# A change to a kernel

A Trainium2 kernel in raw Bass. Each change is traced through the code before it is run; then its result is given, and at the end why.

## The inputs

From the reference program:

~~~python
D_MODEL = 1024
BATCH = 1
SEQ = 256
DEPTH = 2
GRID_W = 64
CTX_LEN = 256
N_MIXERS = 4
EPS = 1e-6
ROPE_THETA = 10000.0
Q_BLOCK = 128
FNET_GROUPS = 8
FNET_GROUP_DIM = D_MODEL // FNET_GROUPS
DIFF_HEAD_DIM = 64
DIFF_HEADS = D_MODEL // (2 * DIFF_HEAD_DIM)
HGRN_EXPAND = 128
HGRN_HEADS = D_MODEL // HGRN_EXPAND
HGRN_HEAD_V = D_MODEL // HGRN_HEADS
HGRN_FORGET_DIM = HGRN_HEADS * HGRN_EXPAND
HGRN_CHUNK = 64
GQA_HEAD_DIM = 128
GQA_Q_HEADS = D_MODEL // GQA_HEAD_DIM
GQA_KV_HEADS = 2
GQA_GROUP = GQA_Q_HEADS // GQA_KV_HEADS
D_FF = -(-8 * D_MODEL // (3 * 256)) * 256
N_FNET_LAYERS = len(range(0, DEPTH, N_MIXERS))
N_DIFF_LAYERS = len(range(1, DEPTH, N_MIXERS))
N_HGRN_LAYERS = len(range(2, DEPTH, N_MIXERS))
N_GQA_LAYERS = len(range(3, DEPTH, N_MIXERS))
DEPTH_2 = 1
N_META = 16
MLA_HEADS = 8
MLA_NOPE = 128
MLA_ROPE = 64
MLA_V = 128
MLA_Q_RANK = 256
MLA_KV_RANK = 256
MLA_WIDTH = MLA_HEADS * MLA_V
ROPE_BASE = 10000.0
NA_HEADS = 16
NA_HEAD_DIM = 64
def setup_inputs(seed=0):
    out = dict(first_inputs(seed))
    for name, value in second_inputs(seed + 1).items():
        if name != "x":
            out[name + "_2"] = value
    return out
def setup_inputs(seed=0):
    import zlib
    import numpy as np
    out = dict(_drawn_inputs(seed))
    spreads = {}
    factors = {'fnet_b_out': 7.473,
     'diff_q_gain': 8.0,
     'diff_k_gain': 8.0,
     'diff_lambda': 2.975,
     'diff_subln_gain': 5.308,
     'norm_w_2': 5.962,
     'q_lat_norm_w_2': 8.0,
     'kv_lat_norm_w_2': 8.0,
     'mla_qn_w_2': 8.0,
     'mla_qpe_w_2': 8.0,
     'mla_kn_w_2': 8.0,
     'mla_kpe_w_2': 8.0,
     'na_q_norm_w_2': 8.0,
     'na_k_norm_w_2': 8.0,
     'na_meta_bias_2': 3.872}
    for name, (base, spread) in spreads.items():
        noise = np.random.default_rng([zlib.crc32(name.encode()), seed]).standard_normal(out[name].shape)
        drawn = base * np.exp(spread * noise) if base else spread * noise
        out[name] = jnp.asarray(drawn.astype(out[name].dtype))
    for name, factor in factors.items():
        out[name] = (out[name] * factor).astype(out[name].dtype)
    return out
~~~

## The kernel

This version passes the check below. Parts that the changes do not touch are left out, as marked.

~~~python
import math
from contextlib import ExitStack
import numpy as np
import concourse.bass as bass
from concourse import mybir
F32 = mybir.dt.float32
F32R = mybir.dt.float32r
ACT = mybir.ActivationFunctionType
ALU = mybir.AluOpType
AX_X = mybir.AxisListType.X
P = 128
D = 1024
KD = D // P
L = 256
LC = 256
NT = L + LC
GRID_W = 64
ROWS = L // GRID_W
EPS = 1e-6
D_FF = 2816
KF = D_FF // P
DIFF_HEADS = 8
DIFF_DIM = 64
LAM_INIT = 0.8 - 0.6 * math.exp(-0.3 * 1)
N_META = 16
L2 = L + N_META
MLA_HEADS, MLA_NOPE, MLA_ROPE, MLA_V, MLA_RANK = 8, 128, 64, 128, 256
NA_HEADS, NA_DIM, NA_WIN_R, NA_WIN_C = 16, 64, 8, 16
REL_R, REL_C = 2 * NA_WIN_R - 1, 2 * NA_WIN_C - 1
MASKED = -1e30
RAW_SLOTS = 4
SPLIT_SLOTS = 4
AHEAD = SPLIT_SLOTS
SLAB = 2048
HALF = SLAB // 2
IN_QLAT, IN_KVLAT, IN_KPE, IN_GMLA = 0, 256, 512, 576
IN_NAQ, IN_NAK, IN_NAV, IN_GNA = 1600, 2624, 3648, 4672
SLOTS_R = 2 * ROWS - 2
RUN = REL_C * (SLOTS_R - 1) + GRID_W
RUNS_AT = 6400
BIAS_W = N_META + SLOTS_R * GRID_W + N_META
def shape_tables():
# ... lines 43 to 60 left out
    col = np.tile(np.arange(GRID_W, dtype=f32), ROWS)
    ang = np.concatenate([row[:, None] * inv, col[:, None] * inv], -1).astype(f32).T
    ang_d = np.tile(ang, (4, 1))
# ... lines 64 to 66 left out
    ang_m = np.tile(ang, (4, 1))
# ... lines 68 to 74 left out
        "mask": mask, "fold": np.arange(P)[:, None] % 32 == np.arange(8),
        "trig": trig, "dft_c": np.cos(ang_g), "dft_ns": -np.sin(ang_g), "dft_s": np.sin(ang_g),
    }
TABLE_COLS = {"ident": P, "ones": P, "fold": 8, "half": P, "rot": P, "cos_d": L, "sin_d": L, "cos_m": L2, "sin_m": L2,
              "mask": GRID_W, "trig": 2 * L, "dft_c": P, "dft_ns": P, "dft_s": P}
N_KEPT = 10
ROTARY_AT = sum(list(TABLE_COLS.values())[:list(TABLE_COLS).index("cos_d")])
FIRST = 2 * P + 8
KEPT = sum(list(TABLE_COLS.values())[:N_KEPT])
FOURIER = 3 * P + 2 * L
SPAN = 30 + 32
PAR_ROWS = {"norm_gain": 4 * KD, "fnet_b": KD, "norm_w": KD, "q_lat": 2, "kv_lat": 2, "subln": 1, "dq": 1,
            "dk": 1, "qn": 1, "kn": 1, "qpe": 1, "kpe": 1, "naq": 1, "nak": 1, "lam_a": 1, "lam_b": 1,
            "c": KD, "c_ctx": KD}
PAR_AT = {}
for _name, _n in PAR_ROWS.items():
    PAR_AT[_name] = sum(PAR_ROWS[x] for x in list(PAR_ROWS)[:list(PAR_ROWS).index(_name)])
N_PAR = sum(PAR_ROWS.values())
N_ADA = 2 * 6 * KD
def slab_starts():
    stages = [("fnet_out", 4), ("ffn0_in", 22), ("ffn0_out", 11),
              ("diff_k", 4), ("diff_q", 4), ("diff_v", 4), ("diff_out", 4), ("ffn1_in", 22), ("ffn1_out", 11),
              ("kpe", 1), ("lat", 2), ("gmla", 4), ("mix", 8),
              ("gna", 4), ("naq", 4), ("nak", 4), ("out2", 8)]
    at, out = 0, {}
    for name, n in stages:
        out[name] = at
        at += n
    out["end"] = at
    return out
G = slab_starts()
NAV_G = [G["mix"] + 2 * s for s in range(4)]
UQ_G = [G["mix"] + 1, G["mix"] + 3]
UKV_G = [G["mix"] + 5, G["mix"] + 7]
FNET_OUT_Q = [2 * G["fnet_out"] + m for m in range(KD)]
ADA_GROUPS = [dict(at=0, step=8, n=2, slots=("raw0", "raw1", "raw2", "raw3")),
              dict(at=4, step=8, n=2, slots=("free", "ex", "raw2", "raw3")),
              dict(at=16, step=4, n=2, slots=("x0", "x1", "free", "ex")),
              dict(at=24, step=4, n=4, slots=("x0", "x1", "free", "ab0", "ab1", "x0", "x1", "free")),
              dict(at=40, step=4, n=3, slots=("ab0", "ab1", "x0", "x1", "free", "ab0"))]
ADA_SLOTS = ("raw0", "raw1", "raw2", "raw3", "free", "ex", "x0", "x1", "ab0", "ab1")
ADA_SLABS = []
for _g, _group in enumerate(ADA_GROUPS):
    _group.update(first=len(ADA_SLABS), pairs_before=sum(x["n"] for x in ADA_GROUPS[:_g]))
    for _i, _slot in enumerate(_group["slots"]):
        ADA_SLABS.append(dict(group=_g, p=_i // 2, half=_i % 2, slot=_slot,
                              use=sum(x["slot"] == _slot for x in ADA_SLABS)))
    _group["end"] = len(ADA_SLABS)
N_ADA_SLABS = len(ADA_SLABS)
def build(nc, d, out):
    with ExitStack() as ctx:
        def sb(name, shape, dt=F32):
            return ctx.enter_context(nc.sbuf_tensor(name, shape, dt))
        def sem(name):
            return ctx.enter_context(nc.semaphore(name))
        ps = ctx.enter_context(nc.psum_tensor("ps", [P, 8, 512], F32))
        x_lat = sb("x_lat", [P, KD, L])
        x_ctx = sb("x_ctx", [P, KD, LC])
        x_meta = sb("x_meta", [P, KD, N_META])
        HW = L2 + L
        hh = sb("hh", [P, KD, HW], F32R)
        hl = sb("hl", [P, KD, HW], F32R)
        ah = sb("ah", [P, 2, HW], F32R)
        al = sb("al", [P, 2, HW], F32R)
        raw = sb("raw", [P, RAW_SLOTS, SLAB])
        wh = sb("wh", [P, SPLIT_SLOTS, HALF], F32R)
        wl = sb("wl", [P, SPLIT_SLOTS, HALF], F32R)
        big = sb("big", [P, 13824])
        tab = sb("tab", [P, KEPT])
        ex = sb("ex", [P, 2, 2, 512])
        sq = sb("sq", [P, 2, HW])
        rstd = sb("rstd", [P, 2, HW])
        nrm = sb("nrm", [P, 2, HW])
        t1 = sb("t1", [P, L2])
        rows = big[:, 12000:12000 + 2 * P]
        par = sb("par", [P, N_ADA + N_PAR])
        ada = sb("ada", [P, 2, 6 * KD, 2])
        ada_flat = ada[:].rearrange("p l s c -> p (l s) c")
        ada_buf = [big[:, 11264:13312], ex[:].rearrange("p a b c -> p (a b c)")]
# ... lines 154 to 165 left out
        T, at = {}, 0
# ... lines 167 to 169 left out
        def view(at, n, pattern=None, **kw):
            v = big[:, at:at + n]
            return v.rearrange(pattern, **kw) if pattern else v
        xin = view(0, 4096, "p (t d) -> p t d", t=4)
        AB_AT, TRIG_AT = 4096, 8192
# ... lines 175 to 185 left out
        def ada_slot(name):
            if name == "ex":
                v = ex[:].rearrange("p a b c -> p (a b c)")
            elif name[0:3] == "raw":
                v = raw[:, int(name[3]), :]
            else:
                at = {"x0": 0, "x1": SLAB, "ab0": AB_AT, "ab1": AB_AT + SLAB, "free": 11264}[name]
                v = view(at, SLAB)
            return v.rearrange("p (k n) -> p k n", k=4)
# ... lines 195 to 214 left out
        def nv_of(t, at, n):
            if t < 2:
                return nv_real[:, t, at:at + n]
            if at < 512:
                return tab[0:N_META, ROTARY_AT + at:ROTARY_AT + at + n]
            return x_ctx_flat[0:N_META, 6 * L + at - 512:6 * L + at - 512 + n]
        def par_of(name, k=0, n=1):
            at = N_ADA + PAR_AT[name] + k
            return par[:, at:at + n]
# ... lines 224 to 227 left out
        s_adaw = {n: sem(f"ada_slab_landed_{n}") for n in ADA_SLOTS}
        s_adau = sem("ada_slabs_used")
        s_zero = sem("condition_window_zeroed")
        s_tok = sem("token_rstd")
# ... lines 232 to 299 left out
        def positive(eng, s, value):
            if type(value) is int and value <= 0:
                return
            eng.wait_ge(s, value)
        def raw_half(at):
            g, half = divmod(at, 2)
            v = raw[:, g % RAW_SLOTS, :]
            if G["ffn0_out"] <= g < G["ffn0_out"] + 11 or G["ffn1_out"] <= g < G["ffn1_out"] + 11 \
                    or g >= G["out2"]:
                return v[:, half * D:(half + 1) * D], D, 1
            if g == G["kpe"]:
                return v[:, half * 256:(half + 1) * 256], 256, 1
            k, n = (2, 768) if g in UQ_G else (2, 1024) if g in UKV_G else (KD, 256)
            v = v[:, 0:k * n].rearrange("p (k n) -> p k n", k=k)[:, :, half * n // 2:(half + 1) * n // 2]
            return v, k * n // 2, k
        def split_half(which, at):
            _, n, k = raw_half(at)
            v = which[:, at % SPLIT_SLOTS, 0:n]
            return v.rearrange("p (k n) -> p k n", k=k) if k > 1 else v
        def round_half(act, q, at):
            act.wait_ge(landed[at // 2 % RAW_SLOTS], 2 * (q - at) + 16 * (at // 2 // RAW_SLOTS + 1))
            positive(act, used, q - SPLIT_SLOTS + 1)
            nc.scalar.activation(split_half(wh, at), raw_half(at)[0], ACT.Copy).then_inc(rounded, 1)
        def split_low(dve, q, at):
            dve.wait_ge(rounded, q + 1)
            nc.vector.tensor_tensor(split_half(wl, at), raw_half(at)[0], split_half(wh, at).bitcast(F32),
                                    ALU.subtract).then_inc(split, 1)
        def load_slab(sp, g, at, src, k, n):
            positive(sp, split, 2 * (g - RAW_SLOTS + 1))
            sp.dma_start(raw[:, at % RAW_SLOTS, 0:k * n].rearrange("p (k n) -> p k n", k=k),
                         src.rearrange("(k p) n -> p k n", p=P)).then_inc(landed[at % RAW_SLOTS], 16)
        def tile_of(which, at, k, n):
            return which[:, at % SPLIT_SLOTS, 0:k * n].rearrange("p (k n) -> p k n", k=k)
        def product(o, w_hi, w_lo, m_hi, m_lo, first, last, **kw):
            nc.tensor.matmul(o, w_hi, m_hi, start=first, stop=False, **kw)
            nc.tensor.matmul(o, w_hi, m_lo, start=False, stop=False, **kw)
            return nc.tensor.matmul(o, w_lo, m_hi, start=False, stop=last, **kw)
        def round_next(act, q, n=1):
            for h in range(q, q + n):
                if h + AHEAD < 2 * G["end"]:
                    round_half(act, h + AHEAD, h + AHEAD)
        def split_next(dve, q, n=1):
            for h in range(q, q + n):
                if h + AHEAD < 2 * G["end"]:
                    split_low(dve, h + AHEAD, h + AHEAD)
        def mod_parts(layer, n, ctx_too):
            sec = 0 if n == 0 else 3
            parts = [(lambda k: x_lat[:, k, :], 0, L, lambda k: gsc[:, layer, n, k, 0:1],
                      lambda k: ada[:, layer, sec * KD + k, 0:1])]
            if ctx_too:
                parts.append((lambda k: x_ctx[:, k, :], L, LC, lambda k: gsc[:, layer, n, k, 1:2],
                              lambda k: ada[:, layer, sec * KD + k, 1:2]))
            return parts
        NORMS = {
# ... lines 354 to 363 left out
        BASE, SPLIT_BASE, at = {}, {}, 0
        at_s = 0
        for name, (tiles, *_rest) in NORMS.items():
            BASE[name], SPLIT_BASE[name] = at, at_s
            at += tiles
            at_s += tiles if _rest[2] is not None else 0
        ORDER = list(NORMS)
        SUMS = {"ffn0": [(5, 0, NT)], "diff": [(0, 0, NT)], "ffn1": [(7, 0, L)],
                "second": [(0, 0, L2)], "lat": [(7, 0, L), (6, L, HW)]}
        GATHERED = ["ffn0", "diff", "ffn1", "second"]
        N_ADDED = KD - 2
        sq_acc = big[:, 13312:13824]
        def added_before(name, k):
            return GATHERED.index(name) * (N_ADDED - 1) + max(k, 0)
        def norm_square(act, name, k):
# ... lines 379 to 382 left out
            if name in GATHERED and k >= 2:
                act.wait_ge(s_added, added_before(name, max(k - 2, 1)))
            elif k >= 2:
                act.wait_ge(s_sum, b + k - 1)
            at = 0
# ... lines 388 to 391 left out
        def norm_rstd(act, link, name):
            tiles, dim, parts, _, _ = NORMS[name]
            n = sum(p[2] for p in parts)
            act.wait_ge(s_sum, BASE[name] + tiles)
            for bank, a, b in SUMS[name]:
                ins = nc.scalar.activation(rstd[:, 1, a:b], ps[:, bank, 0:b - a], ACT.Ln, bias=eps_c[:, 0:1],
                                           scale=1.0 / dim)
            link(ins)
            nc.scalar.activation(rstd[:, 0, 0:n], rstd[:, 1, 0:n], ACT.Exp, scale=-0.5).then_inc(s_rstd, 1)
        def norm_round(act, name):
            tiles, _, parts, hi, _ = NORMS[name]
            for k in range(tiles):
                act.wait_ge(s_mul, BASE[name] + k + 1)
                at = 0
                for _, off, w, _, shift in parts:
                    ins = nc.scalar.activation(hi[:, k, off:off + w], nrm[:, k % 2, at:at + w], ACT.Identity,
                                               bias=shift(k) if shift else 0.0)
                    at += w
                ins.then_inc(s_hh, 1)
        def norm_act(act, link, name):
            for k in range(NORMS[name][0]):
                norm_square(act, name, k)
            norm_rstd(act, link, name)
            if NORMS[name][3] is not None:
                norm_round(act, name)
        def norm_dve(dve, name):
# ... lines 418 to 421 left out
            def scaled(k):
                if k >= 2:
                    dve.wait_ge(s_h, b + k - 1)
                at = 0
                for src, _, w, scale, _ in parts:
                    ins = nc.vector.scalar_tensor_tensor(out=nrm[:, k % 2, at:at + w], in0=src(k),
                                                         scalar=scale(k), in1=rstd[:, 0, at:at + w],
                                                         op0=ALU.mult, op1=ALU.mult)
                    at += w
                ins.then_inc(s_mul, 1)
            def shifted(k):
                dve.wait_ge(s_mul, b + k + 1)
                if hi is not None:
                    dve.wait_ge(s_hh, sb_ + k + 1)
                at = 0
                for _, off, w, _, shift in parts:
                    src = nrm[:, k % 2, at:at + w]
                    if hi is None:
                        ins = nc.vector.tensor_scalar(h32[:, k, off:off + w], src, shift(k), None, ALU.add)
                    else:
# ... lines 442 to 447 left out
            for k in range(tiles):
                if k + 1 < tiles:
                    scaled(k + 1)
                shifted(k)
        def squares_added(pool, name):
            n = sum(p[2] for p in NORMS[name][2])
            for k in range(1, N_ADDED):
                pool.wait_ge(s_sq, BASE[name] + k + 1)
                if k == 1:
                    positive(pool, s_sum, BASE[name])
                else:
                    pool.wait_ge(s_added, added_before(name, k - 1))
                first = sq[:, 0, 0:n] if k == 1 else sq_acc[:, 0:n]
                nc.gpsimd.tensor_tensor(sq_acc[:, 0:n], first, sq[:, k % 2, 0:n], ALU.add).then_inc(s_added, 1)
# ... lines 462 to 475 left out
        def norm_pe(pe, name):
            for k in range(NORMS[name][0]):
                norm_sum(pe, name, k)
        def unit(kind, q, k, col, cols, width, frees, **kw):
            return dict(kind=kind, q=q, k=k, col=col, cols=cols, w=width, frees=frees, **kw)
        def seg(dst, a, b):
            return (dst, a, b)
        DIFF_UNITS, LAT_UNITS, GATE_UNITS, MLA_UNITS, NA_GATE_UNITS, NA_UNITS = [], [], [], [], [], []
# ... lines 484 to 502 left out
        def query_units(h):
            q = 2 * UQ_G[h // 4] + h // 2 % 2
            return [unit("head", q, 2, h % 2 * hd, P, L, 0, red="ones", dim=128, gain="qn", rope=None,
                         out=[seg(qn[:, h, :], 0, L)], src=0),
                    unit("head", q, 2, h % 2 * hd + P, MLA_ROPE, L, h % 2, red="ones", dim=64, gain="qpe",
                         rope=("cos_m", "sin_m", L), out=[], dst=qp[0:MLA_ROPE, h, :], src=0)]
        def key_value_units(h2):
            q = 2 * UKV_G[h2 // 2] + h2 % 2
            keys = [unit("head", q, 2, j * 256, P, L2, 0, red="ones", dim=128, gain="kn", rope=None,
                         out=[seg(kn[:, 2 * h2 + j, :], 0, L2)], src=L) for j in range(2)]
            values = [unit("token", q, 2, None, 256, P if t < 2 else N_META, int(t == 2), tok=L + t * P, src=L,
                           dst=mv[0:(P if t < 2 else N_META), t, h2 * 256:(h2 + 1) * 256]) for t in range(3)]
            return keys + values
        def na_value_units(s):
            return [unit("token", 2 * NAV_G[s] + 1, KD, 0, 256, P if t < 2 else N_META, 2 * (t == 2), tok=t * P,
                         dst=nv_of(t, s * 256, 256)) for t in range(3)]
# ... lines 519 to 542 left out
        PHASES = [DIFF_UNITS, LAT_UNITS, GATE_UNITS, MLA_UNITS, NA_GATE_UNITS, NA_UNITS]
        n_unit = n_head = n_rope = n_copy = n_mid = 0
        for phase in PHASES:
            for u in phase:
                u["u"] = n_unit
                n_unit += 1
                n_mid += not u["frees"]
                u["mid"] = n_mid
                if u["kind"] == "head":
# ... lines 552 to 559 left out
        ALL_UNITS = [u for phase in PHASES for u in phase]
        ROPED = [u for u in ALL_UNITS if u.get("rope")]
        def unit_out(u):
            bank = u["u"] % 3
            if u["kind"] == "token":
                return ps[0:u["w"], bank, 0:u["cols"]]
            return ps[0:u["cols"], bank, 0:u["w"]]
        def unit_done(eng, u):
            if u["frees"]:
                eng.wait_ge(used, u["q"] + 1)
            else:
                eng.wait_ge(s_unit, u["mid"])
        def unit_start(pe, u, first_of_half):
            if first_of_half:
                pe.wait_ge(split, u["q"] + 1)
            if u["u"] >= 3:
                v = ALL_UNITS[u["u"] - 3]
                if v["kind"] == "head":
                    pe.wait_ge(s_unrm, v["h"] + 1)
                else:
                    pe.wait_ge(s_ucp, v["c"] + 1)
        def unit_tile(u, k):
# ... lines 582 to 586 left out
            if u["kind"] == "token":
                tok = slice(u["tok"], u["tok"] + u["w"])
                if u["col"] is None:
                    def cols(w):
                        return tile_of(w, q, 2, 512)[:, k, :].rearrange("p (h two e) -> p h two e", h=2,
                                                                        two=2)[:, :, 1, :]
                else:
                    def cols(w):
                        at = (q - 1) % SPLIT_SLOTS
                        return w[:, at:at + 2, k * P:(k + 1) * P]
# ... lines 597 to 599 left out
                ins = nc.tensor.matmul(oo, ml[:, k, tok], cols(wh), start=False, stop=last)
            elif q == 2 * G["kpe"] + 1:
                at = q - 1 + k // 4
                m = slice(off, off + u["w"])
# ... lines 604 to 616 left out
        def units_pe(pe, phase, h_base=None, before=0):
            for i in range(len(phase) + 2):
                if i == 0 and h_base is not None:
                    for u in phase[:2]:
                        unit_start(pe, u, True)
                    for k in range(KD):
                        pe.wait_ge(s_h, h_base + k + 1)
                        for u in phase[:2]:
                            unit_tile(u, k)
                elif before <= i < len(phase) and (i > 1 or h_base is None):
                    unit_start(pe, phase[i], i == 0 or phase[i - 1]["q"] != phase[i]["q"])
                    for k in range(phase[i]["k"]):
                        unit_tile(phase[i], k)
# ... lines 630 to 643 left out
        def halves_after(phase, i):
            halves = []
            if 1 <= i <= len(phase) and phase[i - 1]["frees"] == 2:
                halves.append(phase[i - 1]["q"])
            if i < len(phase) and phase[i]["frees"]:
                halves.append(phase[i]["q"] + 1 - phase[i]["frees"])
            return halves
# ... lines 651 to 709 left out
        def chunk_plan(keys):
            return [(a, min(P, keys - a)) for a in range(0, keys, P)]
        ATT = {
            "diff": dict(heads=8, maps=2, keys=NT, scale=DIFF_DIM ** -0.5, pair=1),
            "mla": dict(heads=8, maps=1, keys=L2, scale=(MLA_NOPE + MLA_ROPE) ** -0.5, pair=1),
            "na": dict(heads=8, maps=2, keys=L2, scale=NA_DIM ** -0.5, pair=1),
        }
        step_base = head_base = group_base = map_base = 0
# ... lines 718 to 724 left out
        def scores_of(a, h, t, c):
            q = slice(t * P, (t + 1) * P)
            if a["name"] == "diff":
                r = slice(64 * c, 64 * c + 64)
                return [(dq[r, h, q], dk[r, h, :])]
            return [(qn[:, h, q], kn[:, h, :]), (qp[0:MLA_ROPE, h, q], kp[0:MLA_ROPE, :])]
        def values_of(a, h, j, n):
            v = dv if a["name"] == "diff" else mv
            return v[0:n, j, h * P:(h + 1) * P]
        def turned(a):
            return wT if a["name"] == "diff" else wT3
        def score_bank(a, i, c):
            return (i % 2) * a["maps"] + c
        def o_psum(a, f):
            return ps[:, 6 + f % 2, 0:L]
# ... lines 740 to 776 left out
        def sub_sum(pe, a, h):
            pe.wait_ge(s_osq, h + 1)
            nc.tensor.matmul(ps[:, 6 + h % 2, L:2 * L], T["ones"], sq[:, h % 2, 0:L], start=True,
                             stop=True).then_inc(s_osum, 1)
# ... lines 781 to 822 left out
        def o_out(a, f, which):
            return which[:, f, L2:L2 + L] if a["name"] == "mla" else which[:, f, 0:L]
        def o_round(act, a, f):
            act.wait_ge(s_on, a["g0"] + f + 1)
            nc.scalar.activation(o_out(a, f, hh), nrm[:, f % 2, 0:L], ACT.Copy).then_inc(s_or, 1)
        def o_split(dve, a, f):
            dve.wait_ge(s_or, a["g0"] + f + 1)
            nc.vector.tensor_tensor(o_out(a, f, hl), nrm[:, f % 2, 0:L], o_out(a, f, hh).bitcast(F32),
                                    ALU.subtract).then_inc(s_os, 1)
# ... lines 832 to 834 left out
            def inverse(i):
                dve.wait_ge(s_ex, a["m0"] + (i + 1) * a["maps"])
                return mark(nc.vector.reciprocal(rc[:, i % 2, 0:a["maps"]], sm[:, i % 2, 0:a["maps"]]))
# ... lines 838 to 884 left out
        A_NA = ATT["na"]
        NA_STEPS, NA_S0, NA_M0, NA_G0, NA_H0 = A_NA["steps"], A_NA["s0"], A_NA["m0"], A_NA["g0"], A_NA["h0"]
        def na_max_done(i):
            return NA_S0 + 2 * (i + 1)
# ... lines 889 to 979 left out
        def outproj_part(pe, q, m, ks, n, first_wait):
            pe.wait_ge(split, q + 1)
            for k in ks:
                first_wait(k)
                product(ps[:, m % 4, 0:n], tile_of(wh, q, KD, P)[:, k, :], tile_of(wl, q, KD, P)[:, k, :],
                        hh[:, k, 0:n], hl[:, k, 0:n], k == 0, False)
# ... lines 986 to 1006 left out
        X_OF = {"ffn0": X_FNET, "diff": X_FFN0, "ffn1": X_DIFF, "second": X_FFN1}
# ... lines 1008 to 1011 left out
        def _(sp):
            def load(g, src, k, n):
                load_slab(sp, g, g, src, k, n)
# ... lines 1015 to 1022 left out
            def ada_load(i):
                slab = ADA_SLABS[i]
                group = ADA_GROUPS[slab["group"]]
                before = [j for j in range(i) if ADA_SLABS[j]["slot"] == slab["slot"]]
                if before:
                    sp.wait_ge(s_adau, before[-1] + 1)
                elif slab["slot"] in ("x0", "x1"):
                    sp.wait_ge(s_f1, KD)
                elif slab["slot"] in ("ab0", "ab1"):
                    sp.wait_ge(s_f2, KD)
                elif slab["slot"] == "free":
                    sp.wait_ge(s_turn, 1)
                layer, block = divmod(group["at"] + slab["p"] * group["step"], 6 * KD)
                sp.dma_start(ada_slot(slab["slot"]),
                             d["w_ada"][layer, slab["half"] * 512:(slab["half"] + 1) * 512, block * P:block * P + 512]
                             .rearrange("(k p) n -> p k n", p=P)).then_inc(s_adaw[slab["slot"]], 16)
            def ada_loads(first, end):
                for i in range(first, end):
                    ada_load(i)
            def fnet_load(s):
                load(G["fnet_out"] + s, d["fnet_w_out"][0, :, s * 256:(s + 1) * 256], KD, 256)
            ada_loads(0, 4)
            for s in range(2):
                sp.wait_ge(s_adau, s + 1)
                fnet_load(s)
            ada_loads(4, 10)
            for s in (2, 3):
                sp.wait_ge(s_adau, 4 + s + 1)
                fnet_load(s)
            ada_loads(10, 15)
            def ffn0(i, at):
                g = G["ffn0_in"]
                for j in range(2):
                    load_slab(sp, g + 2 * i + j, at + j, d["ffn_w_in"][0, :, bass.ds(i * 256 + j * D_FF, 256)],
                              KD, 256)
            ffn0(0, G["ffn0_in"])
            ada_loads(15, N_ADA_SLABS)
            with sp.Fori(0, 5) as i:
                for t in range(2):
                    ffn0(2 * i + 1 + t, G["ffn0_in"] + 2 + 2 * t)
            def ffn_out(layer, g, s, at):
                load_slab(sp, g, at, d["ffn_w_out"][layer, bass.ds(s * 256, 256), :], 2, D)
            def ffn_out_all(layer, g0):
                for s in range(3):
                    ffn_out(layer, g0 + s, s, g0 + s)
                with sp.Fori(0, 2) as i:
                    for j in range(4):
                        ffn_out(layer, g0 + 3 + j + i * 4, i * 4 + 3 + j, g0 + 3 + j)
# ... lines 1071 to 1074 left out
            for s in range(4):
                load(G["diff_out"] + s, d["diff_w_out"][0, :, s * 256:(s + 1) * 256], KD, 256)
            def ffn1(i, t, at):
                for j in range(2):
                    load_slab(sp, G["ffn1_in"] + 2 * t + j, at + j,
                              d["ffn_w_in"][1, :, bass.ds(t * 256 + j * D_FF, 256)], KD, 256)
            ffn1(0, 0, G["ffn1_in"])
            with sp.Fori(0, 5) as i:
                for t in range(2):
                    ffn1(i, 2 * i + 1 + t, G["ffn1_in"] + 2 + 2 * t)
            ffn_out_all(1, G["ffn1_out"])
            w_in = d["w_in_2"]
            load(G["kpe"], w_in[0, :, IN_KPE:IN_KPE + MLA_ROPE], KD, MLA_ROPE)
            load(G["lat"], w_in[0, :, IN_QLAT:IN_QLAT + 256], KD, 256)
            load(G["lat"] + 1, w_in[0, :, IN_KVLAT:IN_KVLAT + 256], KD, 256)
            for s in range(4):
                load(G["gmla"] + s, w_in[0, :, IN_GMLA + s * 256:IN_GMLA + (s + 1) * 256], KD, 256)
            for s in range(4):
                load(NAV_G[s], w_in[0, :, IN_NAV + s * 256:IN_NAV + (s + 1) * 256], KD, 256)
                if s < 2:
                    load(UQ_G[s], d["w_uq_2"][0, :, s * 768:(s + 1) * 768], 2, 768)
                else:
                    load(UKV_G[s - 2], d["w_ukv_2"][0, :, (s - 2) * 1024:(s - 1) * 1024], 2, 1024)
            for g, col in ((G["gna"], IN_GNA), (G["naq"], IN_NAQ), (G["nak"], IN_NAK)):
                for s in range(4):
                    load(g + s, w_in[0, :, col + s * 256:col + (s + 1) * 256], KD, 256)
            for s in range(8):
                load(G["out2"] + s, d["w_out_2"][0, s * 256:(s + 1) * 256, :], 2, D)
            for t in range(2):
                sp.wait_ge(s_fo, t + 1)
                sp.wait_ge(s_fov, t + 1)
                sp.dma_start(out[0, t * P:(t + 1) * P, :], big[:, t * D:(t + 1) * D]).then_inc(s_out, 16)
            sp.wait_ge(s_out, 32)
        @block.gpsimd
        def _(pool):
            def modulation(i):
                for h in range(4):
                    if type(i) is int and i == 0:
                        pool.wait_ge(s_x, X_FNET + KD)
                        pool.wait_ge(s_adau, N_ADA_SLABS)
                    else:
                        pool.wait_ge(s_am, i * 32 + (8 * h - 24))
                    pool.dma_start(ada_buf[h // 2][:, h % 2 * 1024:(h % 2 + 1) * 1024]
                                   .rearrange("p (k n) -> p k n", k=4),
                                   d["w_ada"][1, h % 2 * 512:(h % 2 + 1) * 512,
                                              bass.ds(i * 512 + (512 + h // 2 * 256), 256)]
                                   .rearrange("(k p) n -> p k n", p=P)).then_inc(s_adal[h], 16)
            squares_added(pool, "ffn0")
            modulation(0)
            pool.dma_start(tab[:, FIRST:], d["tables"][:, FIRST:]).then_inc(s_tab, 16)
            pool.dma_start(meta_b[:, :], bass.AP(tensor=d["meta_bias"].tensor, offset=0,
                                                 ap=[[0, P], [1, NA_HEADS * N_META]])).then_inc(s_metab, 16)
            with pool.Fori(1, 11) as i:
                modulation(i)
            pool.wait_ge(s_metab, 16)
            pool.wait_ge(s_tab, 16)
            for name in ("diff", "ffn1", "second"):
                squares_added(pool, name)
            pool.wait_ge(s_on, ATT["mla"]["g0"] + ATT["mla"]["groups"])
            flat = NA_HEADS * REL_R * REL_C
            for half in range(2):
                first = flat - 1 - (NA_HEADS - 1) * REL_R * REL_C - (NA_WIN_R - 1 - 2 - half) * REL_C \
                    - (NA_WIN_C - 1) - (RUN - 1)
                pool.dma_start(runs[64 * half:64 * half + 64, :, :],
                               bass.AP(tensor=d["rel_bias_rev"].tensor, offset=first,
                                       ap=[[1, 64], [REL_R * REL_C, NA_HEADS], [1, RUN]])).then_inc(s_runs, 16)
            pool.wait_ge(s_runs, 32)
            for h in range(NA_HEADS):
                s = h % 4
                if h >= 4 and h % 2 == 0:
                    pool.wait_ge(s_mx, na_max_done(h - 3))
                at = RUNS_AT + (NA_HEADS - 1 - h) * RUN + RUN - 1
                run = bass.AP(tensor=big, offset=at, ap=[[13824, P], [-REL_C, SLOTS_R], [-1, GRID_W]])
                mask = bass.AP(tensor=tab, offset=sum(list(TABLE_COLS.values())[:N_KEPT - 1]), ap=[[KEPT, P], [0, SLOTS_R], [1, GRID_W]])
                for c in (0, N_META + SLOTS_R * GRID_W):
                    nc.gpsimd.tensor_copy(bias[:, s, c:c + N_META], meta_b[:, h * N_META:(h + 1) * N_META])
                nc.gpsimd.tensor_tensor(
                    bias[:, s, N_META:N_META + SLOTS_R * GRID_W].rearrange("p (j c) -> p j c", j=SLOTS_R),
                    run, mask, ALU.add).then_inc(s_bias, 1)
        @block.scalar
        def _(act):
            def link(ins):
                a_count[0] += 1
                ins.then_inc(a_ch, 1)
                act.wait_ge(a_ch, a_count[0])
            def exp_and_ln():
                nc.scalar.preload_act_table_set("natural_log_exp_and_others")
# ... lines 1162 to 1204 left out
            def silu_gate(i, j, n, gtile, q):
                act.wait_ge(used, q + 1)
                positive(act, s_act, gtile + 2 * i + j - 1)
                nc.scalar.activation(nrm[:, j, 0:n], ps[:, j, 0:n], ACT.Silu).then_inc(s_silu, 1)
            def act_round(layer, k, at, n, q0):
                if type(k) is not int or k >= 2:
                    act.wait_ge(used, k + (q0 - 1))
                nc.scalar.activation(ah[:, at % 2, 0:n], big[:, bass.ds(k * n, n)], ACT.Copy)\
                    .then_inc(s_ar, 1)
# ... lines 1214 to 1236 left out
            def first_rounds(layer, n, q0):
                act.wait_ge(s_act, layer * KF + 2)
                for k in range(2):
                    act_round(layer, k, k, n, q0)
            def ffn0_turn(i, at):
                for j in range(4):
                    round_half(act, i * 4 + (q + j + AHEAD), at + j + AHEAD)
                    if j < 2:
                        silu_gate(i, j, NT, 0, i * 4 + (q + j))
                    if j == 1 and type(i) is int and i == 10:
                        first_rounds(0, NT, 2 * G["ffn0_out"])
            ffn0_turn(0, q)
# ... lines 1249 to 1266 left out
            def ffn1_turn(i, at):
                first = i * 4 + q1
                for j in range(4):
                    round_half(act, first + (j + AHEAD), at + j + AHEAD)
                    if j < 2:
                        silu_gate(i, j, L, KF, first + j)
                    if j == 1 and type(i) is int and i == 10:
                        first_rounds(1, L, 2 * G["ffn1_out"])
            ffn1_turn(0, q1)
# ... lines 1276 to 1294 left out
            nc.scalar.activation(big[:, 0:512], ps[:, 0, :], ACT.Copy).then_inc(s_fo, 1)
            act.wait_ge(used, 2 * G["end"])
            nc.scalar.activation(big[:, D:D + 512], ps[:, 2, :], ACT.Copy).then_inc(s_fo, 1)
        @block.vector
        def _(dve):
            def link(ins):
                v_count[0] += 1
                ins.then_inc(v_ch, 1)
                dve.wait_ge(v_ch, v_count[0])
            def mark(ins):
                v_count[0] += 1
                ins.then_inc(v_ch, 1)
                return v_count[0]
# ... lines 1308 to 1320 left out
            link(nc.vector.tensor_scalar(sml[:, 5:6], sml[:, 4:5], -LAM_INIT, None, ALU.add))
            def ada_copy(gi):
                dve.wait_ge(s_adau, ADA_GROUPS[gi]["end"])
                positive(dve, s_adat, gi)
                nc.vector.tensor_copy(ada_row, ps[:, 6, :]).then_inc(s_adac, 1)
            def ada_group_out(gi):
                g = ADA_GROUPS[gi]
                at, step, n = g["at"], g["step"], g["n"]
                dve.wait_ge(s_adat, gi + 1)
                nc.vector.tensor_tensor(
                    bass.AP(tensor=ada, offset=2 * at, ap=[[4 * 6 * KD, P], [2 * step, n], [2, 4], [1, 2]]),
                    ps[:, 7, 0:32].rearrange("q (m p c) -> q p m c", m=4, p=4)[:, 0:n, :, :],
                    bass.AP(tensor=par, offset=at, ap=[[N_ADA + N_PAR, P], [step, n], [1, 4], [0, 2]]),
                    ALU.add).then_inc(s_adav, n)
            def ada_bias(p, slabs):
                dve.wait_ge(s_asum, slabs)
                bias_of = par[:, bass.ds(p * 4, 4)]
                for c in range(2):
                    ins = nc.vector.tensor_tensor(
                        ada_flat[:, bass.ds(p * 4, 4), c],
                        ps[:, 7, 0:8].rearrange("p (m c) -> p m c", m=4)[:, :, c], bias_of, ALU.add)
                ins.then_inc(s_adav, 1)
            def scaled_gain(layer, n, k=0, width=KD):
                sec = 1 if n == 0 else 4
                for c in range(2):
                    link(nc.vector.scalar_tensor_tensor(
                        out=gsc[:, layer, n, k:k + width, c],
                        in0=ada[:, layer, sec * KD + k:sec * KD + k + width, c], scalar=1.0,
                        in1=par_of("norm_gain", (2 * layer + n) * KD + k, width), op0=ALU.add, op1=ALU.mult))
# ... lines 1350 to 1362 left out
            def context_out(first):
                for k in range(first, first + 2):
                    dve.wait_ge(s_turn, 4 + KD + k)
                    nc.vector.tensor_copy(x_ctx[:, k, :], ps[:, 2 + k % 2, 0:LC]).then_inc(s_turn_v, 1)
            def inner_out(g):
                dve.wait_ge(s_f1, g + 1)
                nc.vector.tensor_copy(ab[:, g, :, :].rearrange("p s n -> p (s n)"), ps[:, 5, :]).then_inc(s_f1v, 1)
            def inner_scaled(g):
                dve.wait_ge(s_f1a, g // 2 + 1)
                dve.wait_ge(s_f1v, g // 2 + 1)
                for k in range(g, g + 2):
                    for c in range(2):
                        ins = nc.vector.tensor_scalar(ab[:, k, c, :], ab[:, k, c, :], gsc[:, 0, 0, k, c:c + 1], None,
                                                      ALU.mult)
                link(ins)
                first = ab[:, g:g + 2, :, 0:1].rearrange("p g s n -> p g (s n)")
                nc.vector.scalar_tensor_tensor(out=first, in0=ada[:, 0, g:g + 2, :], scalar=math.sqrt(L / P),
                                               in1=first, op0=ALU.mult, op1=ALU.add).then_inc(s_f1s, 2)
            def outer_split(g):
                dve.wait_ge(s_f2a, g + 1)
                nc.vector.tensor_tensor(hl[:, g, 0:NT], ps[:, 4 + g % 2, :], hh[:, g, 0:NT].bitcast(F32),
                                        ALU.subtract).then_inc(s_f2v, 1)
# ... lines 1385 to 1389 left out
            context_out(6)
            ada_copy(0)
            inner_out(5)
            ada_group_out(0)
            dve.wait_ge(s_adav, 2)
            scaled_gain(0, 0, 0, 4)
# ... lines 1396 to 1403 left out
            split_low(dve, 3, 3)
            ada_copy(1)
            outer_split(2)
            ada_group_out(1)
            dve.wait_ge(s_adav, 4)
            scaled_gain(0, 0, 4, 4)
# ... lines 1410 to 1412 left out
            for g in range(4, KD):
                outer_split(g)
            ada_copy(2)
            ada_group_out(2)
            dve.wait_ge(s_adav, 6)
            def add_gated(src, layer, sec, m, width, off, x, c):
                return nc.vector.scalar_tensor_tensor(out=x[:, m, :], in0=src[:, off:off + width],
                                                      scalar=ada[:, layer, sec * KD + m, c:c + 1],
                                                      in1=x[:, m, :], op0=ALU.mult, op1=ALU.add)
            for m, q in enumerate(FNET_OUT_Q):
# ... lines 1423 to 1426 left out
                if m == 5:
                    ada_copy(3)
                if m == 6:
                    ada_group_out(3)
                    dve.wait_ge(s_adav, 10)
                    scaled_gain(0, 1)
            def up_times_gate(i, j, n, tile, q):
                dve.wait_ge(used, q + 1)
                dve.wait_ge(s_silu, tile + 2 * i + j + 1)
                nc.vector.tensor_tensor(big[:, bass.ds(i * (2 * n) + j * n, n)], nrm[:, j, 0:n],
                                        ps[:, 2 + j, 0:n], ALU.mult).then_inc(s_act, 1)
            def act_split(layer, k, at, n, q0):
                dve.wait_ge(s_ar, k + (layer * KF + 1))
                nc.vector.tensor_tensor(al[:, at % 2, 0:n], big[:, bass.ds(k * n, n)],
                                        ah[:, at % 2, 0:n].bitcast(F32), ALU.subtract).then_inc(s_as, 1)
# ... lines 1442 to 1452 left out
                    for j in range(8):
                        act_split(layer, i * 8 + (j + 4), j, n, q0)
                        split_low(dve, i * 8 + (q0 + 2 + j + AHEAD), q0 + 2 + j + AHEAD)
                for k in range(18, 20):
                    act_split(layer, k + 2, k, n, q0)
                    split_next(dve, q0 + k)
                for m in range(KD):
                    if m < KD - 1:
                        dve.wait_ge(s_fin, layer * (KD - 1) + m + 1)
                    else:
                        dve.wait_ge(used, q0 + KF)
                    ins = add_gated(ps[:, m, :], layer, 5, m, L, 0, x_lat, 0)
                    if layer == 0:
                        ins = add_gated(ps[:, m, :], layer, 5, m, LC, L, x_ctx, 1)
                    ins.then_inc(s_x, 1)
                split_next(dve, q0 + 20)
                dve.wait_ge(s_x, (X_FFN1 if layer else X_FFN0) + KD)
                norm_dve(dve, norm)
                split_next(dve, q0 + 21)
            norm_dve(dve, "ffn0")
            q = 2 * G["ffn0_in"]
            def ada_products(i, h):
                slab, half = divmod(h, 2)
                acc, base = ada_acc[slab], i * 32 + 16 * slab
                dve.wait_ge(s_adal[h], i * 16 + 16)
                for k in range(4 * half, 4 * half + 4):
                    for c in range(2):
                        w, a = ada_buf[slab][:, k * 256:(k + 1) * 256], acc[:, c * 256:(c + 1) * 256]
                        weight = cond[:, c * KD + k:c * KD + k + 1]
                        if k == 0:
                            positive(dve, s_asum, i * 2 + (slab - 1))
                            ins = nc.vector.tensor_scalar(a, w, weight, None, ALU.mult)
                        else:
                            dve.wait_ge(s_am, base + (2 * k + c - 1))
                            ins = nc.vector.scalar_tensor_tensor(out=a, in0=w, scalar=weight, in1=a,
                                                                 op0=ALU.mult, op1=ALU.add)
                        ins.then_inc(s_am, 1)
            def ffn0_turn(i, at):
                for j in range(4):
                    split_low(dve, i * 4 + (q + j + AHEAD), at + j + AHEAD)
                    if j >= 2:
                        up_times_gate(i, j - 2, NT, 0, i * 4 + (q + j))
                    if j == 1 and type(i) is int and i == 0:
                        ada_copy(4)
                        ada_group_out(4)
                    elif j == 1:
                        ada_bias(i + 12, i * 2)
                    if j == 2 and type(i) is int and i == 10:
                        for k in range(2):
                            act_split(0, k, k, NT, 0)
                    ada_products(i, j)
            ffn0_turn(0, q)
            with dve.Fori(0, 4) as i:
                for t in range(2):
                    ffn0_turn(2 * i + 1 + t, q + 4 + 4 * t)
            for t in (9, 10):
                ffn0_turn(t, q + 4 * t)
            ffn_out(0, G["ffn0_out"], NT, "diff")
            dve.wait_ge(s_tab, 16)
            units_dve(dve, link, DIFF_UNITS)
            att_dve(dve, link, mark, ATT["diff"])
            for m in range(KD):
                q = 2 * G["diff_out"] + m
                dve.wait_ge(used, q + 1)
                add_gated(ps[:, m % 4, :], 1, 2, m, L, 0, x_lat, 0).then_inc(s_x, 1)
                split_next(dve, q)
            dve.wait_ge(s_x, X_DIFF + KD)
            norm_dve(dve, "ffn1")
            q1 = 2 * G["ffn1_in"]
            def ffn1_turn(i, at):
                first = i * 4 + q1
                for j in range(4):
                    split_low(dve, first + (j + AHEAD), at + j + AHEAD)
                    if j >= 2:
                        up_times_gate(i, j - 2, L, KF, first + j)
                    if j == 2 and type(i) is int and i == 10:
                        for k in range(2):
                            act_split(1, k, k, L, 0)
            ffn1_turn(0, q1)
            with dve.Fori(0, 4) as i:
                for t in range(2):
                    ffn1_turn(2 * i + 1 + t, q1 + 4 + 4 * t)
            for t in (9, 10):
                ffn1_turn(t, q1 + 4 * t)
            ffn_out(1, G["ffn1_out"], L, "second")
# ... lines 1538 to 1547 left out
            nc.vector.tensor_copy(big[:, 512:D], ps[:, 1, :]).then_inc(s_fov, 1)
            dve.wait_ge(used, 2 * G["end"])
            nc.vector.tensor_copy(big[:, D + 512:2 * D], ps[:, 3, :]).then_inc(s_fov, 1)
        @block.tensor
        def _(pe):
# ... lines 1553 to 1561 left out
            def ada_slab(i):
                slab = ADA_SLABS[i]
                group = ADA_GROUPS[slab["group"]]
                first, last = i == group["first"], i == group["end"] - 1
                if first:
                    positive(pe, s_adac, slab["group"])
                pe.wait_ge(s_adaw[slab["slot"]], 16 * (slab["use"] + 1))
                at = 30 - 2 * slab["p"]
                for j in range(4):
                    ins = nc.tensor.matmul(ps[32 * j:32 * j + 32, 6, :], condw[:, 4 * slab["half"] + j, at:at + 32],
                                           ada_slot(slab["slot"])[:, j, :], start=first, stop=last)
                ins.then_inc(s_adau, 1)
            def ada_turn(gi):
                group = ADA_GROUPS[gi]
                pe.wait_ge(s_adac, gi + 1)
                positive(pe, s_adav, group["pairs_before"])
                for m in range(4):
                    ins = nc.tensor.matmul(ps[:, 7, 8 * m:8 * m + 2 * group["n"]], ada_row[:, m * P:(m + 1) * P],
                                           T["fold"][:, 0:2 * group["n"]], start=True, stop=True)
                ins.then_inc(s_adat, 1)
            def turn_x(a, ks):
                for k in ks:
                    if k >= 2:
                        pe.wait_ge(s_turn_v, 2 + a * (KD + 1) + k - 1)
                    for t in range(2):
                        ins = nc.tensor.transpose(ps[:, 2 * a + k % 2, t * P:(t + 1) * P],
                                                  xin[:, 2 * a + t, k * P:(k + 1) * P], T["ident"])
                    ins.then_inc(s_turn, 1)
# ... lines 1590 to 1600 left out
            def fnet_inner(g):
                if g >= 2:
                    pe.wait_ge(s_f1v if g % 2 else s_f1a, g // 2)
                for s in range(2):
                    if g == 0:
                        pe.wait_ge(s_trig, s + 1)
                    for t in range(2):
                        ins = nc.tensor.matmul(ps[:, 4 + g % 2, s * L:(s + 1) * L],
                                               xin[:, 2 * s + t, g * P:(g + 1) * P], trig_x[:, s, t, :],
                                               start=(t == 0), stop=(t == 1))
                ins.then_inc(s_f1, 1)
# ... lines 1612 to 1625 left out
            def fnet_dense(k):
                pe.wait_ge(s_f2v, k + 1)
                for m in range(4):
                    if k == 0:
                        pe.wait_ge(split, m + 1)
                    ins = product(ps[:, m, 0:NT], tile_of(wh, m, KD, P)[:, k, :], tile_of(wl, m, KD, P)[:, k, :],
                                  hh[:, k, 0:NT], hl[:, k, 0:NT], k == 0, k == KD - 1)
                    if k == KD - 1:
                        ins.then_inc(used, 1)
# ... lines 1635 to 1697 left out
            def ada_sum(i, slab):
                pe.wait_ge(s_am, i * 32 + 16 * (slab + 1))
                if slab == 0:
                    pe.wait_ge(s_adav, i + 13)
                for m in range(2):
                    for c in range(2):
                        at = 4 * slab + 2 * m + c
                        ins = nc.tensor.matmul(ps[:, 7, at:at + 1],
                                               ada_acc[slab][:, c * 256 + m * P:c * 256 + (m + 1) * P],
                                               T["ones"][:, 0:1], start=True, stop=True)
                ins.then_inc(s_asum, 1)
            def half_ffn(q, at, n, bank, h_base=None):
                order = [(m, k) for m in range(2) for k in range(KD)] if h_base is None else \
                    [(m, k) for k in range(KD) for m in range(2)]
                for m, k in order:
                    if k == 0:
                        pe.wait_ge(split, q + (m + 1))
                    if h_base is not None and m == 0:
                        pe.wait_ge(s_h, h_base + k + 1)
                    ins = product(ps[:, bank + m, 0:n], tile_of(wh, at + m, KD, P)[:, k, :],
# ... lines 1718 to 1763 left out
            def ffn0_turn(i, at, h_base=None):
                first = i * 4 + q
                positive(pe, s_silu, i * 2)
                half_ffn(first, at, NT, 0, h_base)
                if h_base is None:
                    ada_sum(i - 1, 1)
                else:
                    for k in range(24, N_ADA_SLABS):
                        ada_slab(k)
                    ada_turn(4)
                positive(pe, s_act, i * 2)
                half_ffn(first + 2, at + 2, NT, 2)
                ada_sum(i, 0)
# ... lines 1777 to 1788 left out
            def head_split(k):
                pe.wait_ge(s_os, k + 1)
            def diff_tail(i):
                if i in (steps + 1, steps + 3):
                    pe.wait_ge(s_ex, ATT["diff"]["maps"] * steps)
                    for m in range(i - steps - 1, i - steps + 1):
                        outproj_part(pe, diff_out[m], m, range(5), L, head_split)
# ... lines 1796 to 1799 left out
            def ffn1_turn(i, at, h_base=None):
                first = i * 4 + q1
                positive(pe, s_silu, i * 2 + KF)
                half_ffn(first, at, L, 0, h_base)
                positive(pe, s_act, i * 2 + KF)
                half_ffn(first + 2, at + 2, L, 2)
# ... lines 1806 to 1822 left out
            def mla_tail(i):
                a = ATT["mla"]
                if a["steps"] <= i < a["steps"] + 3:
                    pe.wait_ge(s_ex, a["m0"] + a["steps"])
                    u = NA_GATE_UNITS[i - a["steps"]]
                    unit_start(pe, u, True)
                    for k in range(KD):
                        unit_tile(u, k)
# ... lines 1831 to 1859 left out
            def na_tail(i):
                if i == NA_STEPS + 1:
                    pe.wait_ge(s_mx, na_max_done(NA_STEPS - 1))
                    out_half(0)
# ... lines 1864 to 1866 left out
def kernel(**inputs):
    import concourse.bacc as _bacc
    from concourse.bass_utils import run_bass_kernel_spmd as _run
    def flat(name, *shape):
        return np.ascontiguousarray(inputs[name]).reshape(*shape)
# ... lines 1872 to 1894 left out
    d = {n[3:]: nc.dram_tensor(n, a.shape, mybir.dt.from_np(a.dtype), kind="ExternalInput").ap()
         for n, a in arrays.items()}
    out = nc.dram_tensor("out_0", (1, L, D), F32, kind="ExternalOutput").ap()
# ... lines 1898 to 1901 left out
~~~

## The check

Each version is built for the chip and then run in the instruction-level simulator with its race detector on. The run must end, and the outputs must be finite and agree with the reference within bounds. A version can fail by a data race, a semaphore race, a deadlock, NaN or inf, wrong values, a read of memory that it has not written, or a refusal by the build. The simulator fills memory that was never written with NaN and refuses most reads of bytes that still belong to an earlier tile.

## Change 1, to the kernel above

~~~diff
--- before.py
+++ after.py
@@ -111,7 +111,7 @@
               dict(at=4, step=8, n=2, slots=("free", "ex", "raw2", "raw3")),
               dict(at=16, step=4, n=2, slots=("x0", "x1", "free", "ex")),
               dict(at=24, step=4, n=4, slots=("x0", "x1", "free", "ab0", "ab1", "x0", "x1", "free")),
-              dict(at=40, step=4, n=3, slots=("ab0", "ab1", "x0", "x1", "free", "ab0"))]
+              dict(at=40, step=4, n=3, slots=("ab0", "ab1", "x0", "x1", "ab0", "ab1"))]
 ADA_SLOTS = ("raw0", "raw1", "raw2", "raw3", "free", "ex", "x0", "x1", "ab0", "ab1")
 ADA_SLABS = []
 for _g, _group in enumerate(ADA_GROUPS):
@@ -1111,7 +1111,7 @@
                 for h in range(4):
                     if type(i) is int and i == 0:
                         pool.wait_ge(s_x, X_FNET + KD)
-                        pool.wait_ge(s_adau, N_ADA_SLABS)
+                        pool.wait_ge(s_adau, ADA_GROUPS[3]["end"])
                     else:
                         pool.wait_ge(s_am, i * 32 + (8 * h - 24))
                     pool.dma_start(ada_buf[h // 2][:, h % 2 * 1024:(h % 2 + 1) * 1024]
@@ -1490,12 +1490,12 @@
             def ffn0_turn(i, at):
                 for j in range(4):
                     split_low(dve, i * 4 + (q + j + AHEAD), at + j + AHEAD)
+                    if j == 2 and type(i) is int and i == 0:
+                        ada_copy(4)
+                        ada_group_out(4)
                     if j >= 2:
                         up_times_gate(i, j - 2, NT, 0, i * 4 + (q + j))
-                    if j == 1 and type(i) is int and i == 0:
-                        ada_copy(4)
-                        ada_group_out(4)
-                    elif j == 1:
+                    if j == 1 and (type(i) is not int or i >= 1):
                         ada_bias(i + 12, i * 2)
                     if j == 2 and type(i) is int and i == 10:
                         for k in range(2):
~~~

### Trace

1. Hunks in order.
 - Hunk 1: `ADA_GROUPS[4]` slots 5 and 6 go from "free", "ab0" to "ab0", "ab1". Slabs 24 and 25 change address, `s_adaw` semaphore and use count.
 - Hunk 2: the pool's `modulation(0)` waits `s_adau` for `ADA_GROUPS[3]["end"]` instead of `N_ADA_SLABS`. This touches `ada_buf` (big 11264:13312 and ex) and the later `tab` and `meta_b` loads.
 - Hunk 3: in DVE `ffn0_turn(0)`, `ada_copy(4)` and `ada_group_out(4)` move from j == 1 to j == 2, behind that trip's `split_low`. The `ada_bias` guard is rewritten.

2. Slab numbers. The groups hold 4, 4, 4, 8 and 6 slabs, so the ends are 4, 8, 12, 20 and 26. Group 4 is slabs 20 to 25: ab0, ab1, x0, x1, ab0, ab1. Earlier holders: ab0 at 15, ab1 at 16, x0 at 17, x1 at 18. Slab 24 therefore waits `s_adau` 21 (after slab 20) and slab 25 waits 22 (after slab 21). Uses are 1, 1, 3, 3, 2, 2. PE waits `16 * (slab["use"] + 1)`, which gives 48 for slab 24 and 48 for slab 25. The reload is ordered by `sp.wait_ge(s_adau, before[-1] + 1)`.

3. Does a new slab collide with the products in big? ab0 and ab1 span 4096:8192. `up_times_gate` at turn i writes 1024i to 1024i+1024, so it reaches 4096 at turn 4. Slabs 24 and 25 are read by PE in turn 0, before the half whose `used` the product awaits. Closed by `dve.wait_ge(used, q + 1)`.

4. Is 20 enough for `modulation(0)`? It overwrites "free" through `ada_buf[0]` and ex through `ada_buf[1]`. The last "free" slab is now 19 and the last ex slab is 11, so `s_adau` of 20 covers both. Whether `condw` shares bytes with `tab[:, FIRST:]`, `meta_b` or `ada_acc` rests on left-out declarations; no guess is made.

5. The `ada_bias` guard: for i = 0 it is skipped, for a loop value and for 9 and 10 it runs, as the old `elif` did. `ps[:, 7]` is still guarded by `pe.wait_ge(s_adav, i + 13)`, since the group pairs total 2+2+2+4+3 = 13.

6. The moved copy. Can DVE reach `ada_copy(4)` when it must? `G["ffn0_in"]` is 4, so q = 8 and `used` stands at 8 after the eight fnet halves. DVE trip j = 0: `split_low` of half 12 waits `rounded` 13. Trip j = 1: half 13, `rounded` 14. Trip j = 2: half 14, `rounded` 15, and only after it `ada_copy(4)`.

7. Who gives `rounded` 15? ScalarE runs `round_half(act, 14, 14)`, whose wait is `positive(act, used, q - SPLIT_SLOTS + 1)`: 14 - 4 + 1 = 11. For halves 12 and 13 the waits are 9 and 10.

8. Who gives `used` 11? PE turn 0 runs `half_ffn(first, at, NT, 0, h_base)` over halves 8 and 9, taking `used` to 10. The tail of `half_ffn` is left out, but `silu_gate` and `up_times_gate` each wait `used, q + 1` per half, so the count is one per half. Half 10 belongs to `half_ffn(first + 2, at + 2, NT, 2)`.

9. What stands between? With `h_base` given, PE runs `ada_slab(24)`, `ada_slab(25)`, then `ada_turn(4)`, which begins `pe.wait_ge(s_adac, gi + 1)`: 5. The increments of `s_adac` come from `ada_copy`, one per group, so the fifth is `ada_copy(4)` itself.

10. The ring: DVE's `split_low` of half 14 needs ScalarE's round of half 14; that needs `used` 11; that needs PE's half 10, queued behind `ada_turn(4)`; that needs `s_adac` 5; that needs `ada_copy(4)`, behind the `split_low` on DVE. In the earlier order the copy sat behind half 13, whose `used` 10 the first `half_ffn` supplies, so the ring was open.

11. Can another path break it? ScalarE's other work at j = 0 and 1 only waits `used` 9 and 10. Slabs 24 and 25 load without DVE's help at this point, so PE really arrives at the wait. No other line increments `used` beyond 10 there.

12. Forecast: the aliasing question in step 4 stays open and is at most possible. The ring in step 10 holds on every schedule, so the run should stop in ffn0 turn 0 with DVE, ScalarE and PE waiting on each other.

Verdict before the run: it deadlocks (chance of passing: 3 in 100).

### Result

The version deadlocked.

~~~text
DeadlockException: Deadlock detected!
simulate(): machine quiescent with 7 timeline(s) still parked — deadlock:
  Core 0: DVE waits for ACT, ACT waits for PE, PE waits for DVE.
  The program has branches, so an instruction said to be still to come may never run.
  Core 0: DVE is stuck at I-3282 (TensorTensor, kernel.py:325): half_rounded (Sem124) is 14 and must be >= 15. ACT I-850 (Activation, kernel.py:322) would add 1, but ACT is stuck at it; 163 more instructions would add to it.
  Core 0: ACT is stuck at I-850 (Activation, kernel.py:322): half_used (Sem126) is 10 and must be >= 11. PE I-6287 (Matmult, kernel.py:336) would add 1, but comes 28 instructions after I-6258, where PE is stuck; 140 more instructions would add to it.
  Core 0: PE is stuck at I-6258 (EventSemaphore, just before kernel.py:1579): ada_group_copied (Sem130) is 4 and must be >= 5. DVE I-3285 (TensorCopy, kernel.py:1325) would add 1, but comes 2 instructions after I-3282, where DVE is stuck.
  Core 0: PL is stuck at I-11564 (FusedRegOps, just before kernel.py:1117): ada_products (Sem136) is 16 and must be >= 24. DVE I-3292 (TensorScalarPtr, kernel.py:1484) would add 1, but comes 7 instructions after I-3282, where DVE is stuck; 143 more instructions would add to it.
  Core 0: SP is stuck at I-11532 (FusedRegOps, just before kernel.py:329): half_split (Sem125) is 14 and must be >= 16. DVE I-3282 (TensorTensor, kernel.py:325) would add 1, but DVE is stuck at it; 163 more instructions would add to it.
~~~

## Trying a fix

Step 10 names the ring: DVE's half 14 `split_low` lacks `rounded` 15 (14 held), ScalarE lacks `used` 11 (10 held), PE lacks `s_adac` 5 (4 held). The repair must put `ada_copy(4)` before that `split_low`; heading trip j == 2 keeps the later place.

~~~diff
--- before.py
+++ after.py
@@ -1490,8 +1490,8 @@
             def ffn0_turn(i, at):
                 for j in range(4):
-                    split_low(dve, i * 4 + (q + j + AHEAD), at + j + AHEAD)
                     if j == 2 and type(i) is int and i == 0:
                         ada_copy(4)
                         ada_group_out(4)
+                    split_low(dve, i * 4 + (q + j + AHEAD), at + j + AHEAD)
                     if j >= 2:
                         up_times_gate(i, j - 2, NT, 0, i * 4 + (q + j))
~~~

After half 13 DVE waits only for `s_adau` 26 and `s_adat` 5, which PE supplies without half 14; PE then reaches half 10. `ada_products(0, 1)` now precedes the copy, but its loads need only `s_adau` 20. The stuck run had `s_am` at 16, so these products had run. A race of the earlier pool loads or products with `condw`, whose place is left out, remains the main risk. Chance of passing: 86 in 100.

The patched version passed the check.

The passing run confirms that the patch cures the ring, giving up the copy's place behind half 14's `split_low`. "must put" is too strong: by the code, moving PE's `ada_turn(4)` to between the second `half_ffn` and `ada_sum(i, 0)` also opens the ring (not run). The two "only" of the try are false: DVE also waits `s_adat` 4, `s_adal[1]` and `s_am`; the pool also waits `s_x`. Hunks 1 and 2 were not tested alone; the patched version was not run on a chip.

## Why change 1 failed

The deciding rule comes from the code: each engine works through its own stream, and no increment can come from behind a wait that needs it. Before the change the copy followed half 13, whose round needs no PE work beyond the first `half_ffn`. A chip would hang too: the Trainium skill's page on debugging hangs lists an unsatisfiable set of semaphore waits as a cause (not run).

The trace in hindsight. Steps 6 to 10 decided it. One detail of step 1 is false, without bearing on the ring: it says that the use counts of slabs 24 and 25 both change, but slab 25's is 2 before and after ("ab0" after slabs 15 and 20, then "ab1" after slabs 16 and 21); only slab 24's changes, from 4 to 2. Step 8 rested on the left-out tail of `half_ffn` for one `used` increment per half; the message's `half_used` and the waiting Matmult bear it out. The "only" of step 11 leaves out the `landed` waits of the rounds of halves 12 and 13; these were met, since `half_rounded` stood at 14. Step 4 left open whether hunk 2's earlier wait lets the pool's loads or DVE's products overwrite live bytes. The patched version keeps that wait of `ADA_GROUPS[3]["end"]`, and the check found no fault in it; a chip's behaviour there is not run. The slab reuse of step 2 also stands in the patched version.

To carry over. When an instruction that another engine waits for is moved behind a later wait on its own queue, follow that wait's producers through each engine in turn and check that no increment it needs is queued behind a wait for the moved instruction.
